# A change to a kernel

A Trainium2 kernel in raw Bass for eight cores. Each change is traced through the code before it is run; then its result is given, and at the end why.

## The inputs

From the reference program:

~~~python
D_MODEL = 1024
BATCH = 2
SEQ = 16384
DEPTH = 4
DEC_BATCH = 8
DEC_SEQ = 32
PAST_LEN = 4096
CHUNK = 64
D_MIX = D_MODEL
D_A = D_MIX // 2
N_A_HEADS = 4
A_HEAD_DIM = D_A // N_A_HEADS
GMLP_CHUNK = 128
D_B = D_MIX // 4
POOL_WINDOWS = (2, 4, 8, 16)
N_POOL_GROUPS = len(POOL_WINDOWS)
POOL_GROUP = D_B // N_POOL_GROUPS
POOL_HIST = max(POOL_WINDOWS) - 1
D_C = D_MIX - D_A - D_B
CONV_W = 3
CONV_HIST = CONV_W - 1
D_IN = 2 * D_A + D_B + 3 * D_C
D_FF = 11 * D_MODEL // 4
EPS = 1e-6
kernel_name = 'hybrid_stream_gmlp_pool_shortconv'
def setup_inputs(seed: int = 0) -> dict:
    key = jax.random.key(seed)
    ks = jax.random.split(key, 24)
    f32 = jnp.float32
    nrm = lambda k, s, sc: jax.random.normal(k, s, f32) * sc
    return {
        'x_prompt': nrm(ks[0], (BATCH, SEQ, D_MODEL), 1.0),
        'x_sample': nrm(ks[1], (DEC_BATCH, DEC_SEQ, D_MODEL), 1.0),
        'state_pool': nrm(ks[2], (DEPTH, DEC_BATCH, POOL_HIST, D_B), 1.0),
        'state_conv': nrm(ks[3], (DEPTH, DEC_BATCH, CONV_HIST, D_C), 1.0),
        'state_ffn_conv': nrm(ks[4], (DEPTH, DEC_BATCH, CONV_HIST, 2 * D_FF), 1.0),
        'norm1_g': 1.0 + nrm(ks[5], (DEPTH, D_MODEL), 0.02),
        'w_in': nrm(ks[6], (DEPTH, D_MODEL, D_IN), D_MODEL ** -0.5),
        'w_s': nrm(ks[7], (DEPTH, N_A_HEADS, GMLP_CHUNK, GMLP_CHUNK), 0.5 * GMLP_CHUNK ** -0.5),
        'b_s': 1.0 + nrm(ks[8], (DEPTH, N_A_HEADS, GMLP_CHUNK), 0.1),
        'w_pool': nrm(ks[9], (DEPTH, N_POOL_GROUPS, POOL_GROUP, POOL_GROUP), POOL_GROUP ** -0.5),
        'pool_scale': 1.0 + nrm(ks[10], (DEPTH, D_B), 0.1),
        'w_conv': nrm(ks[11], (DEPTH, CONV_W, D_C), CONV_W ** -0.5),
        'w_out': nrm(ks[12], (DEPTH, D_MIX, D_MODEL), D_MIX ** -0.5),
        'norm2_g': 1.0 + nrm(ks[13], (DEPTH, D_MODEL), 0.02),
        'w_up': nrm(ks[14], (DEPTH, D_MODEL, 2 * D_FF), D_MODEL ** -0.5),
        'w_fconv': nrm(ks[15], (DEPTH, CONV_W, 2 * D_FF), CONV_W ** -0.5),
        'b_fconv': nrm(ks[16], (DEPTH, 2 * D_FF), 0.02),
        'w_down': nrm(ks[17], (DEPTH, D_FF, D_MODEL), D_FF ** -0.5),
        'final_g': 1.0 + nrm(ks[18], (D_MODEL,), 0.02),
    }
~~~

## The kernel

This version passes the check below. Parts that the changes do not touch are left out, as marked.

~~~python
import numpy as np
import concourse.bass as bass
import concourse.mybir as mybir
from contextlib import ExitStack
from concourse.bass_utils import run_bass_kernel_spmd
F32 = mybir.dt.float32
BF16 = mybir.dt.bfloat16
F16 = mybir.dt.float16
ALU = mybir.AluOpType
AF = mybir.ActivationFunctionType
D = 1024
KC = 8
DEPTH = 4
DFF = 2816
NJ = 22
NCH = 44
# ... lines 17 to 20 left out
HALO = 384
GAP = 2
PX = 14
# ... lines 24 to 26 left out
NSLOT = 8
SLOT = KC * 256
# ... lines 29 to 45 left out
NCST = O_M01 + 2
class Tile:
    def __init__(self, idx, tok0, T, cut, last, out=None):
# ... lines 49 to 62 left out
        self.first = idx == 0
# ... lines 64 to 70 left out
    def n1(self, l):
        if self.first and l == 0:
# ... lines 73 to 84 left out
NFRONT = 4
NBACK = 2
LEAD = NJ - NBACK
NSH = 5
DN_ORDER = [(m, gi) for gi in range(2) for m in range(2)] + [(m, gi) for m in range(2, NSH) for gi in range(2)] + \
    [(m, gi) for gi in range(2) for m in range(NSH, KC)]
OUT_KS = [0, 1, 2, 3, 6, 7, 4, 5]
# ... lines 92 to 98 stand in the diff
def seven(n):
    return n >= DEPTH and n % DEPTH < DEPTH - 1
def npos(n):
    return P_DN + (len(DN_SEVEN) if seven(n) else 2 * KC)
FIRST = [0]
for _n in range(5 * DEPTH):
# ... lines 105 to 111 stand in the diff
    mid = t.D[l] + half
    todo = [(j, [(a0, a1)], 0) for j in range(NFRONT)] + [(j, [(b0, b1)], 1) for j in range(NFRONT)]
    todo += [(j, [(a0, mid), (mid, b1)], 1) for j in range(NFRONT, LEAD)]
    todo += [(j, [(a0, a1)], 0) for j in range(LEAD, NJ)] + [(j, [(b0, b1)], 1) for j in range(LEAD, NJ)]
    out, at, had = [], 0, {}
    for p, (j, cols, ui) in enumerate(todo):
        if len(cols) == 2:
# ... lines 119 to 122 left out
        before = [had[s] for s in spots if s in had]
# ... lines 124 to 130 left out
        self.at = at
# ... lines 132 to 134 left out
class Line:
    def __init__(self, eng):
        self.eng = eng
        self.past = {}
        self.dma_start = eng.dma_start
    def wait_ge(self, sem, value):
        if self.past.get(sem.name, 0) < value:
            self.past[sem.name] = value
            self.eng.wait_ge(sem, value)
PE_SEMS = ["pin", "pv", "pu", "pmix", "pgate", "ppool", "pout", "pn", "pup", "pdn"]
ACT_SEMS = ["hist", "keep", "acc", "p", "seed", "vt", "vf", "u", "qc", "saved", "yp", "sq", "ln", "rs", "ev", "ups", "silu",
# ... lines 146 to 152 stand in the diff
    for _ in range(2):
        nc, counts = program(counts)
    return nc
def program(known):
    nc = bass.Bass("TRN2", target_bir_lowering=False)
    tiles = TILES
    TMAX = max(t.T for t in tiles)
# ... lines 160 to 162 left out
    def din(name, shape):
        return nc.dram_tensor(name, list(shape), F32, kind="ExternalInput").ap()
    def dout(name, shape):
        return nc.dram_tensor(name, list(shape), F32, kind="ExternalOutput").ap()
    xT = din("xT", [128, KC, NTOK + GAP + SAMP])
    cst_d = din("cst", [128, NCST])
# ... lines 169 to 181 left out
    w_dn_d = din("w_dn_r", [DEPTH, KC, 2, 128, BLK])
    seven_d = nc.dram_tensor("w_seven", [DEPTH - 1, KC // 2, 128, 7 * BLK], F16, kind="Internal").ap()
# ... lines 184 to 191 left out
    cst = sb("cst_t", [128, NCST], F32)
# ... lines 193 to 197 left out
    ring = sb("ring", [128, NSLOT, SLOT], BF16)
    xbuf = [sb("m_x0", [128, KC, TMAX], F32), sb("m_x1", [128, KC, T1], F32)]
# ... lines 200 to 208 left out
    fix = sb("fix", [128, DEPTH * NCH, 2], F32)
# ... lines 210 to 243 left out
    s_hid = cv.skip([128, NJ, TW], F16)
    s_f = [[cv.skip([128, 2, FW], F32) for _ in range(NF)] for _ in range(2)]
    s_end = cv.skip([128, 3, 448], F16)
    ub = (cv.top + 63) // 64 * 64
    cv.t = sb("union", [128, ub // 4], F32)
    u_b, vt, P, A1, A2, acc, Q, d_b = [cv.view(s) for s in (s_u, s_vt, s_P, s_A1, s_A2, s_acc, s_Q, s_d)]
    hid_t = cv.view(s_hid)
    first_sq = cv.view((s_hid[0], [128, KC, 512], BF16))
    end_t = cv.view(s_end)
# ... lines 253 to 259 stand in the diff
    nq = [cv.t[:, nqo + i * SQW:nqo + (i + 1) * SQW] for i in range(6)]
    ycf = ycat_t[:].rearrange("p a b -> p (a b)").bitcast(F32)
    yq = [ycf[:, i * SQW:(i + 1) * SQW] for i in range(7)]
    xflat = xbuf[1][:].rearrange("p a b -> p (a b)")
    ioff = [0]
    def ix(n, dt=F32):
# ... lines 266 to 281 left out
    ps = nc.alloc_psum_tensor("ps", [128, 8, 512], F32)
    def C(off, n=1):
        return cst[:, off:off + n]
    S = {}
    value = {}
    steps = {}
    def up(name, *step):
        value[name] = value.get(name, 0) + 1
        steps[(name,) + step] = value[name]
        return S[name], 1
    def up16(name, *step):
        value[name] = value.get(name, 0) + 16
        steps[(name,) + step] = value[name]
        return S[name], 16
    def at(name, *step):
        return S[name], known[(name,) + step] if known else 1
    def slot(n, pos):
        i = FIRST[n] + pos
        return ("fast%d" if seven(n) and pos >= P_DN else "ring%d") % (i % NSLOT), i
    def wview(n, pos):
        return (ring16 if pos >= P_DN else ring)[:, (FIRST[n] + pos) % NSLOT, :]
    def freed_by(n, pos):
        if pos < P_V:
            return "pin", n, 1, pos, 1
        if pos < P_U:
            return "pv", n, tiles[n // DEPTH].chunks(n % DEPTH)[-1][0] // 128
        if pos < P_GB:
            return "pu", n, 2 * (pos - P_U) + 1, 1
        if pos < P_OUT:
            return "pgate", n, 1, 1
        if pos < P_UP:
            return "pout", n, 1, 2 * (pos - P_OUT) + 1
        if pos < P_DN:
            pl = plan_of(tiles[n // DEPTH], n % DEPTH)
            return "pup", n, max(p for p, it in enumerate(pl) if it[0] == pos - P_UP), 1
        if seven(n):
            return ("pdn", n) + DN_SEVEN[pos - P_DN]
        return "pdn", n, 1, (pos - P_DN) // 2
    def w_source(n, pos):
# ... lines 321 to 329 left out
        if pos < P_DN:
            return w_up_d[l, pos - P_UP]
        if seven(n):
            c, q = DN_SEVEN[pos - P_DN]
            return seven_d[l, q][:, LEFT[c] * BLK:(LEFT[c] + 1) * BLK]
        return w_dn_d[l, (pos - P_DN) // 2, (pos - P_DN) % 2]
    def w_place(n, pos):
        return wview(n, pos)[:, 0:BLK] if pos >= P_DN else wview(n, pos)
    def sums(t, i):
        w = (t.T - t.D[0]) // 2
        if i < NPAIR - 1:
# ... lines 341 to 390 left out
    def dn_norm(n, gi):
        return ("n1", n + 1, gi) if n % DEPTH < DEPTH - 1 else ("nf", n // DEPTH, gi)
# ... lines 393 to 396 left out
    for t in tiles[:-1]:
        held[t.idx] = [("st%d" % (2 * t.idx % 4 + gi), 2 * t.idx + gi + 1) for gi in range(2)]
    def tensor_program(eng):
# ... lines 400 to 427 left out
        def h1_half(t, l, n, i, k):
            if t.first and l == 0 or i < 2:
                pe.wait_ge(*at("h", "n1", n, i, k))
        def mixer(t, l, n):
            T = t.T
            halves = t.halves(l)
            def project(gi, s_, j, steps_):
# ... lines 435 to 439 left out
                pe.wait_ge(*at(*slot(n, P_IN + s_)))
# ... lines 441 to 447 left out
            def v_chunk(t0, L):
# ... lines 449 to 451 left out
                for half in range(2):
                    pe.wait_ge(*at(*slot(n, P_V + half)))
                if t.first and l == 0:
# ... lines 455 to 481 left out
            for m in range(4):
                wv = wview(n, P_U + m // 2).rearrange("p (t k m) -> p t k m", t=2, k=KC)
                for gi, (c0, c1) in enumerate(halves):
                    b = take("u", n, m, gi)
                    bank_of["pu", n, m, gi] = b
                    pe.wait_ge(*at(*slot(n, P_U + m // 2)))
# ... lines 488 to 491 left out
            for gi, (q0, q1) in enumerate(halves):
                pieces = [(cs, max(cs, q0), min(cs + 128, q1)) for cs in range(q0 // 128 * 128, q1, 128)]
                banks = [take("ya", n, gi, hd) for hd in range(4)]
                pe.wait_ge(*at("prep", "bias"))
                o_ = l * BSW
                for hd in range(4):
# ... lines 498 to 500 left out
                    while i < len(pieces):
# ... lines 502 to 506 left out
                        elif a > cs or e_ < cs + 128:
# ... lines 508 to 522 left out
                pe.wait_ge(*at("prep", "mask"))
                for cs, a, e_ in pieces:
                    pe.wait_ge(*at("vt", n, cs // 128))
                for hd in range(4):
                    b = banks[hd]
                    for pi, (cs, a, e_) in enumerate(pieces):
# ... lines 529 to 537 left out
                for j in range(2):
                    b = take("yg", n, gi, j)
                    bank_of["pgate", n, gi, j] = b
                    pe.wait_ge(*at(*slot(n, P_GB)))
# ... lines 542 to 544 left out
                for j in range(2):
                    b = take("yp", n, gi, j)
                    bank_of["ppool", n, gi, j] = b
                    pe.wait_ge(*at("wp"))
# ... lines 549 to 553 left out
                for m in range(KC):
# ... lines 555 to 557 left out
                    pe.wait_ge(*at(*slot(n, P_OUT + m // 2)))
                    for i, k in enumerate(OUT_KS):
# ... lines 560 to 567 left out
        def ffn(t, l, n):
            lag = up_lag(t, l)
            done = 0
            for p, (j, cols, ui, fi, fh, _) in enumerate(plan_of(t, l)):
# ... lines 572 to 574 left out
                for t_ in range(2):
# ... lines 576 to 578 left out
                    for i, (a, e_) in enumerate(cols):
# ... lines 580 to 582 left out
                        pe.wait_ge(*at(*slot(n, P_UP + j)))
                        if a == 0:
                            if not t.first:
# ... lines 586 to 597 left out
            for p, (j, cols, ui, fi, fh, _) in enumerate(plan_of(t, l)):
# ... lines 599 to 605 left out
        def down(t, l, n, last_hid):
            opened = {}
            def part(m, gi, ka, kb):
# ... lines 609 to 613 left out
                for k in range(ka, kb):
                    wv = wview(n, P_DN + 2 * m + k % 2)
                    pe.wait_ge(*at(*slot(n, P_DN + 2 * m + k % 2)))
# ... lines 617 to 621 left out
            for g, (m, gi) in enumerate(DN_ORDER):
                if (m, gi) == (NSH + 1, 1):
                    ones(dn_norm(n, 0))
                if m == 0:
                    part(0, gi, 0, LEAD)
                    part(1, gi, 0, LEAD)
                part(m, gi, LEAD if m < 2 else 0, NJ)
                if l == DEPTH - 1 and not t.last and g in (0, 2):
                    ones(("n1", n + 1, g // 2))
        def down_seven(t, l, n, last_hid):
            w = (t.T - t.D[l]) // 2
            where = {}
# ... lines 634 to 640 stand in the diff
                pe.wait_ge(*at(*slot(n, P_DN + DN_SEVEN.index((c, q)))))
                wv = wview(n, P_DN + DN_SEVEN.index((c, q)))
                if c == 2:
                    pe.wait_ge(*at("p1", n, q))
                if c == 3:
                    pe.wait_ge(*at("xpart" if q < 2 else "xd", n, q, 22))
                if c == 4:
                    pe.wait_ge(*at("xd" if q < 2 else "xpart", n, q, 22))
                for i in range(ia, ib):
                    if c == 1:
                        pe.wait_ge(*at("hid", n, last_hid[2 * i, 0]))
                    elif c == 2:
                        pe.wait_ge(*at("hid", n, last_hid[2 * i + 1, 0]))
                    elif c == 3:
                        pe.wait_ge(*at("hid", n, last_hid[2 * i + 1, 1]))
                    elif c == 5:
                        pe.wait_ge(*at("mixv" if i == NPAIR - 1 else "mixp", n, i, 1))
                    elif c == 6:
                        pe.wait_ge(*at("mixv", n, i, 2))
                    elif c == 7:
                        pe.wait_ge(*at("mixv" if i == NPAIR - 1 else "mixp", n, i, 3))
                    else:
                        pe.wait_ge(*at("mixv", n, i, 4))
                    if (c, q, i) == (5, 3, 5):
                        ones(dn_norm(n, 0))
                    mm = eng.matmul(ps[:, b, 0:w], wv[:, i * 128:(i + 1) * 128], right(t, c, i), start=c in (1, 5, 6, 7) and i == 0,
                                    stop=i == NPAIR - 1,
                                    skip_group_check=c in (2, 3, 4))
                if ib == NPAIR:
# ... lines 670 to 678 stand in the diff
            org[0] = t.base
            for l in range(DEPTH):
                mixer(t, l, t.idx * DEPTH + l)
                ffn(t, l, t.idx * DEPTH + l)
        ones(("nf", len(tiles) - 1, 1))
    def scalar_program(eng):
# ... lines 685 to 687 left out
        def square(nid, k, m=None):
            x = xbuf[tile_of(nid).idx % 2]
# ... lines 690 to 704 left out
            emptied[place] = ("add",) + nid + (k,) if k < KC - 2 else sum_step(nid)
            eng.activation(out=scratch(nid, si), in_=x[:, m, a:e_], func=AF.Square).then_inc(*up("sq", *nid, k))
        def root(nid):
            a, e_ = span(nid)
            act.wait_ge(*at("cst"))
# ... lines 710 to 714 left out
        def direct(nid, buf, off, step):
            x = xbuf[0]
            a, e_ = span(nid)
            for k in range(0, KC, step):
                if k == 0:
                    act.wait_ge(*at(*{0: ("xa",), 2: ("xc",), 1: ("xe",)}[nid[2]]))
                if k == 4 and nid[2] == 0:
                    act.wait_ge(*at("xb"))
                sq = eng.activation(out=buf[:, k, off:off + e_ - a], in_=x[:, k, a:e_], func=AF.Square)
            sq.then_inc(*up("dsa", *nid))
        def mixer(t, l, n):
# ... lines 726 to 728 left out
            if n:
                act.wait_ge(*at("pdn", n - 1, *((3, 3) if seven(n - 1) else (1, KC - 1))))
                if not t.first:
# ... lines 732 to 735 left out
            if not t.first:
                act.wait_ge(*at("keep", n - DEPTH))
# ... lines 738 to 743 left out
            def take_p(gi, j):
# ... lines 745 to 748 left out
                ins = eng.activation(out=P[:, j, 16 + c0:16 + e_], in_=ps[:, b, 0:e_ - c0], func=AF.Copy)
                if e_ < c1:
                    ins = eng.activation(out=P[:, j, 16 + PX + e_:16 + PX + c1], in_=ps[:, b, e_ - c0:c1 - c0], func=AF.Copy)
                ins.then_inc(*up("p", n, gi, j))
            def take_v(t0, L):
# ... lines 754 to 757 left out
                if t.last and L < 128:
                    if l:
                        act.wait_ge(*at("vst", l - 1))
# ... lines 761 to 811 left out
            for m in range(4):
                for gi, (c0, c1) in enumerate(halves):
# ... lines 814 to 816 left out
            for gi, (q0, q1) in enumerate(halves):
# ... lines 818 to 826 left out
        def ffn(t, l, n):
# ... lines 828 to 840 left out
            for p, (j, cols, ui, fi, fh, before) in enumerate(plan):
                np_, w = len(cols), cols[0][1] - cols[0][0]
                if p == 2 * NFRONT and not t.last:
                    act.wait_ge(*at("h", "n2", n, 1, KC - 1))
                    eng.activation(out=hhist[:, l, :, :], in_=h[:, :, T:T + 2], func=AF.Copy).then_inc(*up("keep", n))
# ... lines 846 to 871 left out
            for g, (m, gi) in enumerate(DN_ORDER):
                if (m, gi) == (NSH + 1, 1):
                    root(dn_norm(n, 0))
# ... lines 875 to 877 left out
                square(dn_norm(n, gi), m)
        def down_seven(t, l, n):
            w = (t.T - t.D[l]) // 2
            def first(q):
# ... lines 882 to 884 left out
            def summed(gi, k):
                m = SUM_ORDER[gi][k]
                act.wait_ge(*at("xd", n, m // 2, 10 * (m % 2 + 1) + gi + 1))
                square(dn_norm(n, gi), k, m)
            for q in range(2):
                first(q)
            for gi, k in ((0, 0), (1, 0), (0, 1), (1, 1), (1, 2), (0, 2), (1, 3), (0, 3)):
                summed(gi, k)
            for q in range(2, 4):
                act.wait_ge(*at("u2", n, q - 2))
                first(q)
# ... lines 896 to 898 left out
            root(dn_norm(n, 0))
            for k in range(5, KC):
                summed(1, k)
        eng.dma_start(out=xbuf[0][:, 4:8, 96:tiles[0].cin[0]], in_=xT[:, 4:8, 96:tiles[0].cin[0]]).then_inc(*up16("xb"))
# ... lines 903 to 910 left out
    def vector_program(eng):
        dve = Line(eng)
        def scale(nid, ka, kb):
            a, e_ = span(nid)
            t = tile_of(nid)
            x = xbuf[t.idx % 2]
            dve.wait_ge(*at("rs", *nid))
            for k in range(ka, kb):
                if nid == ("n1", 0, 1) and k == 0:
                    dve.wait_ge(*at("xe",))
                if nid == ("n1", 0, 2) and k == 0:
                    dve.wait_ge(*at("xc"))
# ... lines 923 to 932 left out
        def finish_sum(nid):
# ... lines 934 to 936 left out
            eng.tensor_tensor(out=pair, in0=pair, in1=last, op=ALU.add).then_inc(*up("pp", *nid))
            dve.wait_ge(*at("add", *nid, KC - 3))
            dve.wait_ge(*at("pp", *nid))
            eng.tensor_tensor(out=accb[:, acc_at[nid], 0:n], in0=total(nid), in1=pair, op=ALU.add).then_inc(*up("sumv", *nid))
        def masks():
# ... lines 942 to 947 left out
            eng.tensor_tensor(out=wsC[:], in0=wsCf[0:LC], in1=maskC[0:LC].rearrange("p (a b) -> p a b", a=1).broadcast_to([LC, nm, LC]),
                              op=ALU.mult).then_inc(*up("prep", "mask"))
            dve.wait_ge(*at("ie"))
            eng.tensor_copy(out=bsh, in_=bsf).then_inc(*up("prep", "b0"))
            dve.wait_ge(*at("prep", "b0"))
            eng.tensor_tensor(out=bsr, in0=bsf, in1=bsh, op=ALU.subtract).then_inc(*up("prep", "b1"))
            dve.wait_ge(*at("prep", "b1"))
            eng.tensor_scalar(out=bsf, in0=bsh, scalar1=C(O_M01), scalar2=None, op0=ALU.mult).then_inc(*up("prep", "b2"))
            dve.wait_ge(*at("prep", "b2"))
            eng.scalar_tensor_tensor(out=bs2[:], in0=bsr, scalar=C(O_M01 + 1), in1=bsf, op0=ALU.mult,
                                     op1=ALU.add).then_inc(*up("prep", "bias"))
        def sample_rows():
            wf = cst[:, O_WF:O_WF + DEPTH * NCH * 3].rearrange("p (c t) -> p c t", t=3)
            nn = DEPTH * NCH
            dve.wait_ge(*at("if"))
            eng.tensor_tensor(out=fix[:], in0=sffn, in1=wf[:, :, 0:1].broadcast_to([128, nn, 2]), op=ALU.mult).then_inc(*up("prep", "f0"))
            eng.tensor_tensor(out=ftmp, in0=sffn[:, :, 1:2], in1=wf[:, :, 1:2], op=ALU.mult).then_inc(*up("prep", "f1"))
            dve.wait_ge(*at("prep", "f1"))
            eng.tensor_tensor(out=fix[:, :, 0:1], in0=fix[:, :, 0:1], in1=ftmp, op=ALU.add).then_inc(*up("prep", "fix"))
        def mixer(t, l, n):
# ... lines 968 to 970 left out
            x = xbuf[t.idx % 2]
            def product(gi, j):
                c0, c1 = (Q0, t.cin[l]) if gi == 0 else (t.cin[l], T)
                dve.wait_ge(*at("acc", n, gi, j))
                dve.wait_ge(*at("pin", n, gi, 1, j))
                eng.tensor_tensor(out=Q[:, j, 2 + c0:2 + c1], in0=ps[:, bank_of["pin", n, gi, 1, j], 0:c1 - c0], in1=acc[:, j, c0:c1],
                                  op=ALU.mult).then_inc(*up("q", n, gi, j))
            lag = in_lag(t, l)
            for g in range(6):
                if g == lag:
                    for nid in late_norm(n):
                        scale(nid, 0, KC)
                if g in (2, 3):
                    product(0, g - 2)
            if n == 0:
# ... lines 986 to 993 stand in the diff
                wc = O_WCV + (l * 2 + j) * 3
                dve.wait_ge(*at("qc", n, j))
                if t.last:
                    dve.wait_ge(*at("seed", n, 1))
                eng.scalar_tensor_tensor(out=acc[:, j, M:T], in0=Q[:, j, 1 + M:1 + T], scalar=C(wc + 1), in1=acc[:, j, M:T], op0=ALU.mult,
                                         op1=ALU.add).then_inc(*up("conv", n, j, 0))
                dve.wait_ge(*at("conv", n, j, 0))
                eng.scalar_tensor_tensor(out=acc[:, j, M:T], in0=Q[:, j, M:T], scalar=C(wc), in1=acc[:, j, M:T], op0=ALU.mult,
                                         op1=ALU.add).then_inc(*up("conv", n, j, 1))
            dve.wait_ge(*at("saved", n, 0))
            dve.wait_ge(*at("conv", n, 1, 1))
            for j in range(2):
                for half in range(2):
# ... lines 1007 to 1009 left out
                    for (a, e_, o) in ([(M, s0, 0), (s0, T, PX)] if t.last else [(M, T, 0)]):
                        ins = eng.scalar_tensor_tensor(out=d_b[p0:p1, j, a:e_], in0=src[p0:p1, j, 16 + o + a:16 + o + e_],
                                                       scalar=cst[p0:p1, O_INVW + j:O_INVW + j + 1],
                                                       in1=P[p0:p1, j, 16 + o + a:16 + o + e_], op0=ALU.mult, op1=ALU.subtract)
                    if t.first:
                        a0 = 16 + HALO
                        ins.then_inc(*up("dif", n, j, half, 0))
                        dve.wait_ge(*at("dif", n, j, half, 0))
                        dve.wait_ge(*at("pool", n, 3))
                        eng.tensor_tensor(out=src[p0:p1, j, a0:a0 + 16], in0=src[p0:p1, j, a0:a0 + 16],
                                          in1=cst[p0:p1, O_INVC + 16 * j:O_INVC + 16 * j + 16],
                                          op=ALU.mult).then_inc(*up("dif", n, j, half, 1))
                        dve.wait_ge(*at("dif", n, j, half, 1))
                        ins = eng.tensor_tensor(out=d_b[p0:p1, j, HALO:HALO + 16], in0=src[p0:p1, j, a0:a0 + 16],
                                                in1=P[p0:p1, j, a0:a0 + 16], op=ALU.subtract)
                    ins.then_inc(*up("dif", n, j, half))
            for gi, (q0, q1) in enumerate(halves):
# ... lines 1027 to 1031 left out
                for j in range(2):
                    if t.last:
                        dve.wait_ge(*at("vst", l))
# ... lines 1035 to 1038 left out
                for m in range(KC):
# ... lines 1040 to 1043 left out
                    eng.tensor_tensor(out=x[:, m, q0:q1], in0=ps[:, bank_of["pout", n, gi, m], 0:q1 - q0], in1=x[:, m, q0:q1],
                                      op=ALU.add).then_inc(*up("xo", n, gi, m))
                finish_sum(("n2", n, gi))
        def ffn(t, l, n):
            x = xbuf[t.idx % 2]
            plan = plan_of(t, l)
            lag = up_lag(t, l)
            for p, (j, cols, ui, fi, fh, _) in enumerate(plan):
# ... lines 1052 to 1054 left out
                for t_ in range(2):
                    b, c = bank_of["pup", n, p, t_], t_ * NJ + j
                    wo = O_WF + (l * NCH + c) * 3
                    buf = fscr[t_][fi][:, fh:fh + np_, 0:w]
                    dve.wait_ge(*at("ev", n, p, t_))
                    eng.scalar_tensor_tensor(out=buf, in0=ps[:, b:b + np_, 1:w + 1], scalar=C(wo + 1), in1=buf, op0=ALU.mult,
                                             op1=ALU.add).then_inc(*up("tap", n, p, t_, 1))
# ... lines 1062 to 1070 stand in the diff
                        for i_ in range(i):
                            mix(t, n, i_)
                    mix(t, n, i)
            if seven(n):
# ... lines 1075 to 1080 stand in the diff
                    scale(dn_norm(n, 0), 0, KC)
# ... lines 1082 to 1087 stand in the diff
                    finish_sum(dn_norm(n, gi))
                    if gi == 0 and t.first and l < DEPTH - 1 and t.V[l + 1] < HALO:
                        a0 = t.V[l + 1]
                        eng.tensor_scalar(out=x[:, :, a0:HALO], in0=x[:, :, a0:HALO], scalar1=C(O_FLAG), scalar2=None,
                                          op0=ALU.mult).then_inc(*up("flag", n))
                        dve.wait_ge(*at("flag", n))
        def mix(t, n, i):
# ... lines 1095 to 1097 left out
            eng.tensor_tensor(out=t2, in0=b22, in1=t1, op=ALU.subtract).then_inc(*up("mixv", n, i, 2))
            dve.wait_ge(*at("mixv", n, i, 2))
            eng.tensor_tensor(out=t4, in0=b21, in1=t2, op=ALU.subtract).then_inc(*up("mixv", n, i, 4))
        def mix_all(t, n, i, p):
# ... lines 1102 to 1104 left out
            eng.tensor_tensor(out=t3, in0=b22, in1=t1, op=ALU.subtract).then_inc(*up("mixv", n, i, 3))
            dve.wait_ge(*at("mixv", n, i, 3))
            eng.tensor_tensor(out=t1, in0=t1, in1=b11, op=ALU.subtract).then_inc(*up("mixv", n, i, 1))
            dve.wait_ge(*at("mixv", n, i, 1))
            eng.tensor_tensor(out=t2, in0=b22, in1=t1, op=ALU.subtract).then_inc(*up("mixv", n, i, 2))
            dve.wait_ge(*at("mixv", n, i, 2))
            eng.tensor_tensor(out=t4, in0=b21, in1=t2, op=ALU.subtract).then_inc(*up("mixv", n, i, 4))
        def down_seven(t, l, n, x):
            w = (t.T - t.D[l]) // 2
            def grow(q, part, c, name="xd"):
# ... lines 1115 to 1121 left out
                eng.tensor_tensor(out=x[:, m, c0:c1], in0=ps[:, bank_of["pdn", n, c, q], 0:w], in1=x[:, m, c0:c1],
                                  op=ALU.add).then_inc(*up(name, n, q, part))
            def second(q):
# ... lines 1125 to 1128 left out
                eng.tensor_tensor(out=fscr[0][1][:, q % 2, 0:w], in0=ps[:, bank_of["pdn", n, 6, q], 0:w], in1=fscr[0][0][:, q % 2, 0:w],
                                  op=ALU.add).then_inc(*up("u2", n, q))
# ... lines 1131 to 1145 left out
            for q in range(2, 4):
                grow(q, 21, 4)
            finish_sum(dn_norm(n, 0))
            for q in range(2, 4):
                grow(q, 22, 5)
            scale(dn_norm(n, 0), 0, KC)
# ... lines 1152 to 1165 stand in the diff
        eng.memset(ones_b[:], 1.0).then_inc(*up("init", "ones"))
        nid = ("n1", 0, 0)
        a, e_ = span(nid)
        for k in range(1, KC, 2):
            dve.wait_ge(*at("xa" if k < 4 else "xb"))
            ins = eng.tensor_tensor(out=first_sq[:, k, 0:e_ - a], in0=xbuf[0][:, k, a:e_], in1=xbuf[0][:, k, a:e_], op=ALU.mult)
        ins.then_inc(*up("dsv", *nid))
        dve.wait_ge(*at("cst"))
# ... lines 1174 to 1180 left out
    def gpsimd_program(eng):
        pool = Line(eng)
        def load(i):
            if i >= len(WHERE):
                return
            n, pos = WHERE[i]
# ... lines 1187 to 1193 stand in the diff
        def add(nid, k):
            s = total(nid)
            if 1 <= k < KC - 2:
                pool.wait_ge(*at("sq", *nid, k))
                if k > 1:
                    pool.wait_ge(*at("add", *nid, k - 1))
                eng.tensor_tensor(out=s, in0=s, in1=scratch(nid, square_at[nid, k]), op=ALU.add).then_inc(*up("add", *nid, k))
        def mixer(t, l, n):
            F = t.F[l]
            W = 16 + t.T + t.px
            for s_ in range(3):
                refill(n, P_IN + s_)
# ... lines 1206 to 1209 left out
            eng.tensor_tensor(out=A1[:, :, F + 1:W], in0=P[:, :, F + 1:W], in1=P[:, :, F:W - 1], op=ALU.add).then_inc(*up("pool", n, 0))
            pool.wait_ge(*at("pool", n, 0))
            eng.tensor_tensor(out=A2[:, :, F + 3:W], in0=A1[:, :, F + 3:W], in1=A1[:, :, F + 1:W - 2], op=ALU.add).then_inc(*up("pool", n, 1))
            pool.wait_ge(*at("pool", n, 1))
            eng.tensor_tensor(out=A1[:, 1, F + 7:W], in0=A2[:, 1, F + 7:W], in1=A2[:, 1, F + 3:W - 4], op=ALU.add).then_inc(*up("pool", n, 2))
            pool.wait_ge(*at("pool", n, 2))
            eng.tensor_tensor(out=A2[:, 1, F + 15:W], in0=A1[:, 1, F + 15:W], in1=A1[:, 1, F + 7:W - 8], op=ALU.add).then_inc(*up("pool", n, 3))
            for pos in range(P_V, P_GB):
                refill(n, pos)
            for gi in range(2):
                if gi == 1:
                    refill(n, P_GB)
                for m in range(KC):
                    add(("n2", n, gi), m)
                    if gi == 1 and m % 2 == 1:
                        refill(n, P_OUT + m // 2)
        def ffn(t, l, n):
# ... lines 1227 to 1239 left out
            def mix(i):
                b11, b12, b21, b22 = parts(t, i)
                t2, t3, t4 = sums(t, i)
                if i == 0 and l == 0:
                    for st in held[t.idx - 1]:
                        pool.wait_ge(*at(*st))
                for p_ in range(len(plan)):
                    if plan[p_][0] in (2 * i, 2 * i + 1):
                        pool.wait_ge(*at("hid", n, p_))
                eng.tensor_tensor(out=t3, in0=b22, in1=b12, op=ALU.subtract).then_inc(*up("mixp", n, i, 3))
                pool.wait_ge(*at("mixp", n, i, 3))
# ... lines 1251 to 1259 stand in the diff
                        if p == 2 * NFRONT:
                            for i in range(NFRONT // 2):
                                mix(i)
                        elif p > 2 * NFRONT and plan[p - 1][0] % 2 and len(plan[p - 1][1]) == 2:
                            mix(plan[p - 1][0] // 2)
                if np_ == 2 and crossing:
                    nid, k = crossing.pop(0)
                    add(nid, k)
                    if k == KC - 1:
# ... lines 1269 to 1271 left out
                        eng.tensor_tensor(out=pair, in0=pair, in1=end, op=ALU.add).then_inc(*up("add", *nid, KC - 2))
                        pool.wait_ge(*at("add", *nid, KC - 2))
                        eng.tensor_tensor(out=accb[:, acc_at[nid], 0:w1], in0=total(nid), in1=pair, op=ALU.add).then_inc(*up("sump", *nid))
                if last and ui == 1:
                    a0 = t.T - SAMP - cols[-1][0]
                    for t_ in range(2):
                        buf = fscr[t_][fi][:, fh + np_ - 1, a0:a0 + 2]
                        pool.wait_ge(*at("prep", "fix"))
                        pool.wait_ge(*at("tap", n, p, t_))
                        eng.tensor_tensor(out=buf, in0=buf, in1=fix[:, l * NCH + t_ * NJ + j, :], op=ALU.add).then_inc(*up("fixed", n, p, t_))
                if ui == 1:
                    refill(n, P_UP + j)
            gate(len(plan) - 1)
            if seven(n):
                x = xbuf[t.idx % 2]
                def spread(q, part):
# ... lines 1288 to 1292 left out
                    eng.tensor_tensor(out=x[:, m, c0:c1], in0=x[:, m, c0:c1], in1=fscr[0][1][:, q % 2, 0:c1 - c0],
                                      op=ALU.add).then_inc(*up("xu", n, q, part))
                for q0 in (0, 2):
                    for q, part in ((q0, 22), (q0 + 1, 22), (q0, 12), (q0, 21), (q0 + 1, 12), (q0 + 1, 21)):
                        spread(q, part)
                    if q0 == 0:
                        for pos in range(12):
# ... lines 1300 to 1308 stand in the diff
                if gi == 1:
# ... lines 1310 to 1323 stand in the diff
        eng.dma_start(out=wpool[:], in_=wpool_d).then_inc(*up16("wp"))
        for i in range(5, NSLOT):
            load(i)
        for t in tiles:
            org[0] = t.base
            for l in range(DEPTH):
                mixer(t, l, t.idx * DEPTH + l)
                ffn(t, l, t.idx * DEPTH + l)
    def sync_program(eng):
        sp = Line(eng)
        def store(dst, src):
            i = nst[0] % 4
            nst[0] += 1
            eng.dma_start(out=dst, in_=src).then_inc(*up16("st%d" % i, nst[0]))
            return "st%d" % i, nst[0]
        def load_x(t):
            x = xbuf[t.idx % 2]
            for i, (c0, c1) in enumerate([(0, t.cin[0]), (t.cin[0], t.T)]):
                for st in held.get(t.idx - 2, []):
                    sp.wait_ge(*at(*st))
# ... lines 1344 to 1349 stand in the diff
            a, e_ = max(c0, HALO if t.first else 0), min(c1, t.nreal)
            o0 = t.tok0 + a - HALO
            step = 2 if t.last and gi == 1 else KC
            for k in range(0, KC, step):
                sp.wait_ge(*at("fin", "nf", t.idx, gi, k + step - 1))
                store(yT_d[:, k:k + step, o0:o0 + e_ - a], x[:, k:k + step, a:e_])
# ... lines 1356 to 1358 left out
        eng.dma_start(out=xbuf[0][:, 0:4, 96:ca], in_=xT[:, 0:4, 96:ca]).then_inc(*up16("xa"))
        eng.dma_start(out=cst[:], in_=cst_d).then_inc(*up16("cst"))
        eng.dma_start(out=xbuf[0][:, :, 0:96], in_=xT[:, :, 0:96]).then_inc(*up16("xc"))
        eng.dma_start(out=xbuf[0][:, :, ca:tiles[0].T], in_=xT[:, :, ca:tiles[0].T]).then_inc(*up16("xe",))
        for pos in (3, 4):
            sp.wait_ge(*at(*slot(0, pos)))
        for i_, (dst, src) in zip("abcdefgh", [
                (wsTf, wsT_d), (maskt, mask_d), (wsCf[0:LC], wsC_d), (maskC[0:LC], maskC_d), (bsf, bs2_d), (sffn, sffn_d),
                (pso[:, :, 1, :, :], spool_d), (qso[:, :, 1, :, :], sconv_d)]):
            eng.dma_start(out=dst, in_=src).then_inc(*up16("i" + i_))
        for t in tiles:
            for l in range(DEPTH):
                n = t.idx * DEPTH + l
                if l == 0 and t.idx:
# ... lines 1373 to 1391 stand in the diff
            save_y(t, 0)
        nlast = NLAY - 1
        sp.wait_ge(*at("saved", nlast, 1))
        eng.dma_start(out=o_pool, in_=pso[:]).then_inc(*up16("misc", 0))
        eng.dma_start(out=o_conv, in_=qso[:]).then_inc(*up16("misc", 1))
        sp.wait_ge(*at("ups", nlast, NCH - 1))
        eng.dma_start(out=o_ffn, in_=upst[:]).then_inc(*up16("misc", 2))
        save_y(tiles[-1], 1)
        for i in range(4):
            sp.wait_ge(S["st%d" % i], value["st%d" % i])
        sp.wait_ge(*at("misc", 2))
        sp.wait_ge(*at("vst", DEPTH - 1))
    turn = 0
    for n in range(NLAY):
# ... lines 1406 to 1409 left out
        seq += [dn_norm(n, 0), dn_norm(n, 1)]
# ... lines 1411 to 1413 left out
    with ExitStack() as es:
        for n_ in PE_SEMS + ACT_SEMS + DVE_SEMS + POOL_SEMS + DMA_SEMS:
            S[n_] = es.enter_context(nc.semaphore(n_))
# ... lines 1417 to 1438 left out
def prep_shared(inp):
# ... lines 1440 to 1454 left out
    sh["w_dn_r"] = np.ascontiguousarray(wd).reshape(DEPTH, KC, 2, 128, BLK)
# ... lines 1456 to 1478 left out
    wp = f("w_pool")
    wpb = np.zeros((128, DEPTH, 2, 128), np.float32)
    for j in range(2):
        for half in range(2):
            wpb[half * 64:(half + 1) * 64, :, j, half * 64:(half + 1) * 64] = wp[:, 2 * j + half].transpose(1, 0, 2)
# ... lines 1484 to 1509 left out
def run(inp):
# ... lines 1511 to 1516 left out
    sp = np.asarray(inp["state_pool"], np.float32)
# ... lines 1518 to 1522 left out
    for c in range(8):
# ... lines 1524 to 1531 left out
        m["cst"] = prep_cst(inp, i == 0)
        spool = np.zeros((128, DEPTH, 2, 16), np.float32)
        spool[:, :, :, 1:] = sp[:, c].reshape(DEPTH, 15, 2, 128).transpose(3, 0, 2, 1)
# ... lines 1535 to 1568 left out
~~~

## The check

Each version is built for the chip and then run in the instruction-level simulator with its race detector on. The run must end, and the outputs must be finite and agree with the reference within bounds. A version can fail by a data race, a semaphore race, a deadlock, NaN or inf, wrong values, a read of memory that it has not written, or a refusal by the build. The simulator fills memory that was never written with NaN and refuses most reads of bytes that still belong to an earlier tile.

## Change 1, to the kernel above

~~~diff
--- before.py
+++ after.py
@@ -92,7 +92,7 @@
 P_IN, P_V, P_U, P_GB, P_OUT, P_UP, P_DN = 0, 3, 5, 7, 8, 12, 34
 NPAIR = NJ // 2
 BLK = NPAIR * 128
-A11, A12, A22, S1, S2, S3, S4, A21 = range(8)
+A11, A12, A22, S1, S2, S3, S4 = range(7)
 LEFT = {1: A11, 2: A12, 3: S4, 4: A22, 5: S1, 6: S2, 7: S3}
 DN_SEVEN = [(1, 0), (1, 1), (5, 0), (5, 1), (6, 0), (6, 1), (2, 0), (7, 0), (2, 1), (7, 1), (3, 0), (4, 0), (3, 1), (4, 1),
             (1, 2), (1, 3), (6, 2), (6, 3), (2, 2), (7, 2), (2, 3), (7, 3), (4, 2), (4, 3), (5, 2), (5, 3), (3, 2), (3, 3)]
@@ -105,7 +105,7 @@
     FIRST.append(FIRST[-1] + npos(_n))
 WHERE = [(_n, _p) for _n in range(5 * DEPTH) for _p in range(npos(_n))]
 SUM_ORDER = {0: [0, 2, 1, 3, 4, 6, 5, 7], 1: [1, 3, 0, 2, 5, 7, 4, 6]}
-PREP = [(DEPTH // 4 + q // 7, q % 7 * 4, q // 4, q % 4) for q in range(4 * (DEPTH - 1))]
+BLEND_AT = {-1: (0, 1), 7: (2,), 11: (3,)}
 def plan_of(t, l):
     (a0, a1), (b0, b1) = t.outs(l)
     half = (t.T - t.D[l]) // 2
@@ -146,7 +146,7 @@
             "dsa", "p1"]
 DVE_SEMS = ["init", "dsv", "prep", "q", "conv", "dif", "ya", "yg", "xo", "xd", "pp", "sumv", "h", "tap", "fin", "flag", "mixv", "blend", "xpart", "u2"]
 POOL_SEMS = ["pool", "add", "sump", "hid", "fixed", "mixp", "xu"]
-DMA_SEMS = ["ring%d" % i for i in range(NSLOT)] + ["fast%d" % i for i in range(NSLOT)] + ["cst", "wp", "xa", "xb", "xc", "xe", "xl0", "xl1", "vst", "misc", "raw", "put"] + \
+DMA_SEMS = ["ring%d" % i for i in range(NSLOT)] + ["fast%d" % i for i in range(NSLOT)] + ["cst", "wp", "xa", "xb", "xc", "xe", "xl0", "xl1", "vst", "misc", "kept", "put"] + \
     ["i" + c for c in "abcdefgh"] + ["st%d" % i for i in range(4)]
 def build():
     counts = {}
@@ -253,7 +253,7 @@
     ring16 = ring[:].bitcast(F16)
     sums_t = [xb[:].rearrange("p a b -> p (a b)").bitcast(F16)[:, 0:3 * (NPAIR - 1) * 448].rearrange(
         "p (s i c) -> p s i c", s=3, i=NPAIR - 1) for xb in xbuf]
-    stage = xbuf[1][:].rearrange("p a b -> p (a b)").bitcast(F16)[:, 0:8 * BLK].rearrange("p (b c) -> p b c", b=8)
+    stage = xbuf[1][:].rearrange("p a b -> p (a b)").bitcast(F16)[:, 0:8 * BLK].rearrange("p (a b c) -> p a b c", a=2, b=4)
     org = [0]
     u_b, P, A1, A2, acc, Q, d_b, hid, ycat = [Cols(b_, org) for b_ in (u_b, P, A1, A2, acc, Q, d_b, hid_t, ycat_t)]
     fscr = [[cv.view(s) for s in row] for row in s_f]
@@ -634,7 +634,7 @@
             def product(c, q, ia, ib):
                 if ia == 0 and c in (1, 5, 6, 7):
                     where[c, q] = take(*{1: ("xd", n, q, 11), 5: ("xd", n, q, 12), 6: ("u2", n, q), 7: ("xd", n, q, 21)}[c])
-                elif c in (2, 3, 4):
+                elif ia == 0:
                     where[c, q] = where[{2: 1, 3: 5, 4: 7}[c], q]
                 b = where[c, q]
                 bank_of["pdn", n, c, q] = b
@@ -670,9 +670,12 @@
                     mm.then_inc(*up("pdn", n, c, q))
             for c, q in DN_SEVEN[:4]:
                 product(c, q, 0, NPAIR - 1)
-            for c, q in DN_SEVEN[:4]:
+            for c, q in DN_SEVEN[:2]:
                 product(c, q, NPAIR - 1, NPAIR)
-            for c, q in DN_SEVEN[4:]:
+            product(*DN_SEVEN[4], 0, NPAIR - 1)
+            for c, q in DN_SEVEN[2:5]:
+                product(c, q, NPAIR - 1, NPAIR)
+            for c, q in DN_SEVEN[5:]:
                 product(c, q, 0, NPAIR)
         direct(("n1", 0, 0), first_sq, 0)
         for t in tiles:
@@ -986,8 +989,6 @@
                 scale(("n1", 0, 2), 0, KC)
                 scale(("n1", 0, 1), 0, KC)
                 masks()
-            if n == 1:
-                sample_rows()
             for j in range(2):
                 product(1, j)
             for j in range(2):
@@ -1062,9 +1063,6 @@
                     dve.wait_ge(*at("tap", n, p, t_, 1))
                     eng.scalar_tensor_tensor(out=buf, in0=ps[:, b:b + np_, 0:w], scalar=C(wo), in1=buf, op0=ALU.mult,
                                              op1=ALU.add).then_inc(*up("tap", n, p, t_))
-                for k, (l_, p_, lw, q) in enumerate(PREP):
-                    if t.first and (l, p) == (l_, p_ + 3):
-                        blend(k)
                 if seven(n) and p >= 2 * NFRONT + 3 and p % 2 and p < len(plan) - 1:
                     i = (p - 3 - NFRONT) // 2
                     if i == NFRONT // 2:
@@ -1075,6 +1073,12 @@
                 mix_all(t, n, NPAIR - 1, len(plan) - 1)
                 down_seven(t, l, n, x)
                 return
+            sums_too = t.first and l < DEPTH - 1
+            if sums_too:
+                if l == 0:
+                    sample_rows()
+                for q in BLEND_AT[-1]:
+                    blend(l, q)
             for g, (m, gi) in enumerate(DN_ORDER):
                 c0, c1 = dn_cols(n, gi)
                 if (m, gi) == (NSH + 1, 1):
@@ -1082,6 +1086,9 @@
                 dve.wait_ge(*at("pdn", n, gi, m))
                 eng.tensor_tensor(out=x[:, m, c0:c1], in0=ps[:, bank_of["pdn", n, gi, m], 0:c1 - c0], in1=x[:, m, c0:c1],
                                   op=ALU.add).then_inc(*up("xd", n, gi, m))
+                if sums_too:
+                    for q in BLEND_AT.get(g, ()):
+                        blend(l, q)
                 if l == DEPTH - 1 and not t.last and g in (0, 2):
                     scale(("n1", n + 1, g // 2), 0, KC)
                 if m == KC - 1:
@@ -1152,14 +1159,19 @@
             for q in range(2, 4):
                 grow(q, 12, 3)
             finish_sum(dn_norm(n, 1))
-        def blend(k):
-            dve.wait_ge(*at("raw", k))
-            eng.tensor_tensor(out=stage[:, S1], in0=stage[:, A21], in1=stage[:, A22], op=ALU.add).then_inc(*up("blend", k, 1))
-            eng.tensor_tensor(out=stage[:, S3], in0=stage[:, A11], in1=stage[:, A21], op=ALU.subtract).then_inc(*up("blend", k, 3))
-            dve.wait_ge(*at("blend", k, 1))
-            eng.tensor_tensor(out=stage[:, S2], in0=stage[:, S1], in1=stage[:, A11], op=ALU.subtract).then_inc(*up("blend", k, 2))
-            dve.wait_ge(*at("blend", k, 2))
-            eng.tensor_tensor(out=stage[:, S4], in0=stage[:, A12], in1=stage[:, S2], op=ALU.subtract).then_inc(*up("blend", k, 4))
+        def blend(n, q):
+            for pos in range(P_DN + 4 * q, P_DN + 4 * q + 4):
+                dve.wait_ge(*at(*slot(n, pos)))
+            if n or q > 1:
+                dve.wait_ge(*at("put", *divmod(4 * n + q - 2, 4)))
+            a11, a12, a21, a22 = [w_place(n, P_DN + 4 * q + b) for b in range(4)]
+            s1, s2, s3, s4 = [stage[:, q % 2, b] for b in range(4)]
+            eng.tensor_tensor(out=s1, in0=a21, in1=a22, op=ALU.add).then_inc(*up("blend", n, q, 1))
+            eng.tensor_tensor(out=s3, in0=a11, in1=a21, op=ALU.subtract).then_inc(*up("blend", n, q, 3))
+            dve.wait_ge(*at("blend", n, q, 1))
+            eng.tensor_tensor(out=s2, in0=s1, in1=a11, op=ALU.subtract).then_inc(*up("blend", n, q, 2))
+            dve.wait_ge(*at("blend", n, q, 2))
+            eng.tensor_tensor(out=s4, in0=a12, in1=s2, op=ALU.subtract).then_inc(*up("blend", n, q, 4))
         eng.memset(phist[:], 0.0)
         eng.memset(qhist[:], 0.0)
         eng.memset(hhist[:], 0.0).then_inc(*up("init", "hist"))
@@ -1187,7 +1199,11 @@
             if seven(n) and pos >= P_DN:
                 return
             if i >= NSLOT:
-                pool.wait_ge(*at(*freed_by(*WHERE[i - NSLOT])))
+                n_, pos_ = WHERE[i - NSLOT]
+                pool.wait_ge(*at(*freed_by(n_, pos_)))
+                if n_ < DEPTH - 1 and pos_ >= P_DN:
+                    pool.wait_ge(*at("blend", n_, (pos_ - P_DN) // 4, 4))
+                    pool.wait_ge(*at("kept", n_, (pos_ - P_DN) // 4))
             eng.dma_start(out=w_place(n, pos), in_=w_source(n, pos)).then_inc(*up16(*slot(n, pos)))
         def refill(n, pos):
             load(FIRST[n] + pos + NSLOT)
@@ -1251,9 +1267,6 @@
                 eng.tensor_tensor(out=b12, in0=b12, in1=b11, op=ALU.subtract).then_inc(*up("mixp", n, i, 1))
             for p, (j, cols, ui, fi, fh, _) in enumerate(plan):
                 np_, w = len(cols), cols[0][1] - cols[0][0]
-                for k, (l_, p_, lw, q) in enumerate(PREP):
-                    if t.first and (l, p) == (l_, p_):
-                        fetch(k, lw, q)
                 if p:
                     gate(p - 1)
                     if seven(n):
@@ -1300,9 +1313,15 @@
                             refill(n, P_DN + pos)
                         for gi, k in ((0, 0), (1, 0), (0, 1), (1, 1), (1, 2), (0, 2), (1, 3), (0, 3)):
                             add(dn_norm(n, gi), k)
-                for gi, k in ((0, 4), (0, 5), (0, 6), (0, 7), (1, 4), (1, 5), (1, 6), (1, 7)):
-                    add(dn_norm(n, gi), k)
-                for pos in range(12, len(DN_SEVEN)):
+                add(dn_norm(n, 0), 4)
+                for pos in range(12, 22):
+                    refill(n, P_DN + pos)
+                add(dn_norm(n, 0), 5)
+                for pos in range(22, 26):
+                    refill(n, P_DN + pos)
+                for k in (4, 5):
+                    add(dn_norm(n, 1), k)
+                for pos in range(26, len(DN_SEVEN)):
                     refill(n, P_DN + pos)
                 return
             for g, (m, gi) in enumerate(DN_ORDER):
@@ -1310,14 +1329,6 @@
                     refill(n, P_DN + 2 * m)
                     refill(n, P_DN + 2 * m + 1)
                 add(dn_norm(n, gi), m)
-        def fetch(k, lw, q):
-            if k:
-                pool.wait_ge(*at("put", k - 1))
-            else:
-                pool.wait_ge(*at("prep", "fix"))
-            for b, m, par in ((A11, 2 * q, 0), (A12, 2 * q, 1), (A21, 2 * q + 1, 0), (A22, 2 * q + 1, 1)):
-                ins = eng.dma_start(out=stage[:, b], in_=w_dn_d[lw, m, par])
-                ins.then_inc(*up16("raw", k))
         pool.wait_ge(*at("xa"))
         for i in range(5):
             load(i)
@@ -1344,6 +1355,14 @@
                 if t.idx > 1:
                     sp.wait_ge(*at("pdn", (t.idx - 1) * DEPTH + DEPTH - 2, 3, 3))
                 eng.dma_start(out=x[:, :, c0:c1], in_=xT[:, :, t.tok0 + c0:t.tok0 + c1]).then_inc(*up16("xl%d" % i, t.idx))
+        def keep(n, q):
+            for b, pos in ((A11, 0), (A12, 1), (A22, 3)):
+                sp.wait_ge(*at(*slot(n, P_DN + 4 * q + pos)))
+                eng.dma_start(out=seven_d[n, q][:, b * BLK:(b + 1) * BLK], in_=w_place(n, P_DN + 4 * q + pos)).then_inc(*up16("kept", n, q))
+        def put(n, q):
+            sp.wait_ge(*at("blend", n, q, 4))
+            sp.wait_ge(*at("blend", n, q, 3))
+            eng.dma_start(out=seven_d[n, q][:, S1 * BLK:], in_=stage[:, q % 2].rearrange("p b c -> p (b c)")).then_inc(*up16("put", n, q))
         def save_y(t, gi):
             x = xbuf[t.idx % 2]
             c0, c1 = t.outs(DEPTH - 1)[gi]
@@ -1373,19 +1392,23 @@
                     save_y(tiles[t.idx - 1], 1)
                 if l == DEPTH - 1 and not t.last:
                     if t.first:
-                        sp.wait_ge(*at("put", len(PREP) - 1))
+                        sp.wait_ge(*at("put", DEPTH - 2, 3))
                     load_x(tiles[t.idx + 1])
                 if t.last:
                     sp.wait_ge(*at("vf", n))
                     eng.dma_start(out=o_v[:, l, :], in_=vf[t.T - t.chunks(l)[-1][0] - SAMP:t.T - t.chunks(l)[-1][0], :]).then_inc(
                         *up16("vst", l))
-                for k, (l_, p_, lw, q) in enumerate(PREP):
-                    if t.first and l_ == l:
-                        sp.wait_ge(*at("blend", k, 3))
-                        sp.wait_ge(*at("blend", k, 4))
-                        eng.dma_start(out=seven_d[lw, q], in_=stage[:, 0:7].rearrange("p b c -> p (b c)")).then_inc(*up16("put", k))
+                if t.first and l < DEPTH - 1:
+                    keep(n, 0)
+                    keep(n, 1)
+                    put(n, 0)
+                    put(n, 1)
+                    for q in (2, 3):
+                        keep(n, q)
+                        put(n, q)
                 if seven(n):
-                    sp.wait_ge(*at("put", len(PREP) - 1))
+                    sp.wait_ge(*at("put", l, 3))
+                    sp.wait_ge(*at("kept", l, 3))
                     for pos in range(P_DN, npos(n)):
                         sp.wait_ge(*at(*freed_by(*WHERE[FIRST[n] + pos - NSLOT])))
                         eng.dma_start(out=w_place(n, pos), in_=w_source(n, pos)).then_inc(*up16(*slot(n, pos)))
~~~

### Trace

1. The hunks, in the diff's order.
   - A21 goes; S1..S4 stay 3..6. PREP is replaced by `BLEND_AT = {-1: (0, 1), 7: (2,), 11: (3,)}`. Semaphore `raw` becomes `kept`.
   - `stage` keeps its 8*BLK float16 in xbuf[1], now as two buffers of four blocks.
   - PE `down_seven`: `elif ia == 0`, and product (6,0) is opened before the first four products close.
   - DVE: `sample_rows()` moves from n == 1 to the end of the n == 0 up phase. `blend(k)` becomes `blend(n, q)`, reading ring slots.
   - Pool: `load` gains waits on `blend` and `kept`, the adds and refills of the seven path are reordered, and `fetch` goes.
   - SP: new `keep` and `put`, new waits, and a new issue order in the layer loop.

2. Block layout. `(pos - P_DN) // 2` is m and `% 2` the parity, so 4q..4q+3 are A11, A12, A21, A22 of row pair q. `keep` pairs `(A11, 0), (A12, 1), (A22, 3)` with columns 0, 1, 2, and `put` writes from S1*BLK = 3*BLK four blocks s1, s2, s3, s4. That is the `LEFT` numbering, 7*BLK in total. The formulas are the old ones. `w_place` gives the float16 view for these positions. SP's copies are float16 to float16, so no cast is asked of HWDGE. The layout holds.

3. Stage size and overlay. 8 * 1408 * 2 = 22528 bytes per partition, as before. The old `fetch` waited for ("prep","fix") before its first stage write. Is that order lost? `sample_rows()` now runs on DVE just before `blend(0, 0)`, also on DVE. The final `fix` add reads ftmp, and a later DVE write follows it; a wait for a later DVE increment, such as the one for `blend`'s step 1, covers the add. Its RAW step f1 is waited. `masks` ran earlier on the same queue. The placement of sffn and ftmp is in left-out lines; a DVE write behind such a wait is covered wherever they lie, while `s1` and `s3` of `blend(0, 0)`, which come before it, rest on where ftmp lies. `load_x(tiles[1])` waits for ("put", 2, 3), the total of all puts.

4. Deadlock in the plain down phase, layer 0. Up refills for j = 14..21 load down positions 0..7, waiting only on `pup`, so blends 0 and 1 can start before g = 0. Pool at g = 2 refills positions 0 and 1 (loads 8, 9), waiting for `pdn`, ("blend",0,0,4) and ("kept",0,0). At g = 3 it loads 10, 11; at g = 5 and g = 7 it loads 12..15 with q = 1. `blend(0, 2)` after g = 7 needs 8..11, which do not depend on it. `blend(0, 3)` after g = 11 needs 12..15, loaded behind blend 1. Refills of m = 4 (g = 9) and m = 5 (g = 13) need blend 2; m = 6, 7 (g = 14, 15) need blend 3. Each is reachable, and SP's keep 0, keep 1, put 0, put 1, keep 2, put 2, keep 3, put 3 follows the same direction. No cycle.

5. Ring reuse. New readers of slots are `blend` and `keep`. The load that overwrites waits for blend's step 4, which counts steps 1, 3 and 2 as well, and for `kept` of that q. For n_ = 0..2 only, which matches `t.first and l < DEPTH - 1`. Reading before the load lands is closed by the slot waits in both. What remains is whether the `kept` wait means what it says.

6. `kept`, with numbers. Each `keep` issues three DMAs, each `.then_inc(*up16("kept", n, q))`. keep(0,0) records 48, keep(0,1) 96. Between them SP waits only for `slot(n, P_DN + 4 * q + pos)`, that is loads of positions 4, 5, 7. Those loads replace up-weight slots and wait on `pup`, so nothing makes keep(0,1) wait for keep(0,0) to finish. All six DMAs may be in flight on one semaphore. Pool meanwhile waits `kept` >= 48 before loading position 8 over position 0.
   Can other increments meet it? Yes: 48 may be reached with engine completions of keep(0,1) while an engine of keep(0,0) has not finished. The Trainium skill's DMA page says exactly this of two DMAs in flight on one semaphore, and that completion is not FIFO per issuing engine. The pool DMA may then overwrite bytes that keep(0,0) still reads. Does another wait order it? The accompanying `pdn` and ("blend",0,0,4) waits come from PE and DVE, neither of which waits for `kept`. Nothing closes this.

7. `put`, with numbers. put(0,0) records 16, put(0,1) 32. SP issues put(0,1) after ("blend",0,1,4), and `blend(0, 1)` skips its put wait because `n or q > 1` is false. So both puts may be in flight. `blend(0, 2)` waits `divmod(0, 4)` = (0,0), value 16, before overwriting stage[0]. put(0,1)'s increments can stand in for missing ones of put(0,0). The same holds for `blend(0, 3)`, which waits (0,1) = 32 with put(0,2) possibly in flight. The removed version chained these: `fetch` waited for `put` k-1, `blend` for `raw` k, and the put for `blend` k, so one was in flight at a time. This is a second instance of the same fault.

8. Remaining waits on these semaphores. ("put", 2, 3) is a grand total and safe. ("kept", l, 3) at n >= 4 comes after the pool has waited for later values and the tile has moved on, so it adds nothing. `blend` increments come from one in-order engine.

9. PE. `product(*DN_SEVEN[4], 0, NPAIR - 1)` opens (6,0), waiting ("mixv", n, i, 2) for i < 10. `mix` produces those inside the up phase. Five groups are open, each from its own `take`, and `take` itself is left out. At ia = 10 no branch fires and `where` is already set. For c = 2, 3, 4 ia is always 0. Consistent.

10. Pool, seven path. Positions 12..21 are refilled before add (0,5); real loads begin at 20, waiting on PE (2,3) and (7,3). Does PE need add (0,5) by then? `finish_sum(dn_norm(n, 0))` needs it, and its users are `ones` in (5,3), position 25, and grow 22, behind (3,2) at 26. Both lie later. Refill 25 needs (5,3), whose `ones` needs only add (0,5), already issued. Adds (1,4), (1,5) need xd 22, after `finish_sum`, and precede refill 26. Adds with k = 6, 7 did nothing. No cycle in the printed lines.

11. Weighing. Layout, overlay, ring waits and queue order come out sound. The faults are the shared counters: `kept` 48 is met first, at Pool's load of position 8 in layer 0, and `put` 16 follows at `blend(0, 2)`. Both are intermediate waits on a semaphore with a later DMA already in flight, present by construction and independent of values. A data race on the ring or stage would be its consequence and ranks second. The forecast is a semaphore race, with residual doubt only over whether the simulator treats one queue's DMAs as ordered.

Verdict before the run: it fails with a semaphore race (chance of passing: 12 in 100).

### Result

The version failed with a semaphore race.

~~~text
SemaphoreRace: Pool (I-51456) waits for semaphore $182 kept >= 48, which can be met by SP (I-57130) (incremented it to 16), SP (I-57132) (incremented it to 32), SP (I-57134) (incremented it to 48) and also by SP (I-57136) (incremented it to 64), SP (I-57138) (incremented it to 80), SP (I-57140) (incremented it to 96): on hardware the wait may pass after either.
~~~

## Trying a fix

Steps 6 and 7 found this fault. Pool's `kept >= 48` before position 8 counts keep(0,0), I-57130 to I-57134; keep(0,1), I-57136 to I-57140, is unordered. `put` has the same slip. Each needs one counter per parity of q, with final waits covering both.

~~~diff
--- before.py
+++ after.py
@@ -147,5 +147,5 @@
 DVE_SEMS = ["init", "dsv", "prep", "q", "conv", "dif", "ya", "yg", "xo", "xd", "pp", "sumv", "h", "tap", "fin", "flag", "mixv", "blend", "xpart", "u2"]
 POOL_SEMS = ["pool", "add", "sump", "hid", "fixed", "mixp", "xu"]
-DMA_SEMS = ["ring%d" % i for i in range(NSLOT)] + ["fast%d" % i for i in range(NSLOT)] + ["cst", "wp", "xa", "xb", "xc", "xe", "xl0", "xl1", "vst", "misc", "kept", "put"] + \
+DMA_SEMS = ["ring%d" % i for i in range(NSLOT)] + ["fast%d" % i for i in range(NSLOT)] + ["cst", "wp", "xa", "xb", "xc", "xe", "xl0", "xl1", "vst", "misc", "kept0", "kept1", "put0", "put1"] + \
     ["i" + c for c in "abcdefgh"] + ["st%d" % i for i in range(4)]
 def build():
@@ -1164,5 +1164,5 @@
                 dve.wait_ge(*at(*slot(n, pos)))
             if n or q > 1:
-                dve.wait_ge(*at("put", *divmod(4 * n + q - 2, 4)))
+                dve.wait_ge(*at("put%d" % (q % 2), *divmod(4 * n + q - 2, 4)))
             a11, a12, a21, a22 = [w_place(n, P_DN + 4 * q + b) for b in range(4)]
             s1, s2, s3, s4 = [stage[:, q % 2, b] for b in range(4)]
@@ -1204,5 +1204,5 @@
                 if n_ < DEPTH - 1 and pos_ >= P_DN:
                     pool.wait_ge(*at("blend", n_, (pos_ - P_DN) // 4, 4))
-                    pool.wait_ge(*at("kept", n_, (pos_ - P_DN) // 4))
+                    pool.wait_ge(*at("kept%d" % ((pos_ - P_DN) // 4 % 2), n_, (pos_ - P_DN) // 4))
             eng.dma_start(out=w_place(n, pos), in_=w_source(n, pos)).then_inc(*up16(*slot(n, pos)))
         def refill(n, pos):
@@ -1359,9 +1359,9 @@
             for b, pos in ((A11, 0), (A12, 1), (A22, 3)):
                 sp.wait_ge(*at(*slot(n, P_DN + 4 * q + pos)))
-                eng.dma_start(out=seven_d[n, q][:, b * BLK:(b + 1) * BLK], in_=w_place(n, P_DN + 4 * q + pos)).then_inc(*up16("kept", n, q))
+                eng.dma_start(out=seven_d[n, q][:, b * BLK:(b + 1) * BLK], in_=w_place(n, P_DN + 4 * q + pos)).then_inc(*up16("kept%d" % (q % 2), n, q))
         def put(n, q):
             sp.wait_ge(*at("blend", n, q, 4))
             sp.wait_ge(*at("blend", n, q, 3))
-            eng.dma_start(out=seven_d[n, q][:, S1 * BLK:], in_=stage[:, q % 2].rearrange("p b c -> p (b c)")).then_inc(*up16("put", n, q))
+            eng.dma_start(out=seven_d[n, q][:, S1 * BLK:], in_=stage[:, q % 2].rearrange("p b c -> p (b c)")).then_inc(*up16("put%d" % (q % 2), n, q))
         def save_y(t, gi):
             x = xbuf[t.idx % 2]
@@ -1393,5 +1393,6 @@
                 if l == DEPTH - 1 and not t.last:
                     if t.first:
-                        sp.wait_ge(*at("put", DEPTH - 2, 3))
+                        for q in (2, 3):
+                            sp.wait_ge(*at("put%d" % (q % 2), DEPTH - 2, q))
                     load_x(tiles[t.idx + 1])
                 if t.last:
@@ -1408,6 +1409,7 @@
                         put(n, q)
                 if seven(n):
-                    sp.wait_ge(*at("put", l, 3))
-                    sp.wait_ge(*at("kept", l, 3))
+                    for q in (2, 3):
+                        sp.wait_ge(*at("put%d" % (q % 2), l, q))
+                        sp.wait_ge(*at("kept%d" % (q % 2), l, q))
                     for pos in range(P_DN, npos(n)):
                         sp.wait_ge(*at(*freed_by(*WHERE[FIRST[n] + pos - NSLOT])))
~~~

keep(0,2) waits for a load into position 8, which Pool issues only after keep(0,0) has completed; the same chain links later pairs of one parity. put(n,q) follows a blend that waited for the previous put of its parity, so every uncounted increment is ordered. Two more semaphores are needed, likely within the 256 on the core, of which some are reserved. The main risk is a fault hidden so far, in the stage overlay, in `take` or in the reordered seven path, since those lines are partly left out. Chance of passing: 80 in 100.

The patched version passed the check.

The run confirms that separating the counters of `kept` and `put` by parity clears the race; the patched version was not run on a chip. It cures the fault: the batches stay in flight together, no engine waits for an earlier batch that it did not wait for before, and no part of the change is given up. The `put` half was never tested alone. The forecast's doubts over `take` and the stage overlay rested on left-out lines.

## Why change 1 failed

The rule that decides the case is on the DMA page of the Trainium skill: up to 16 engines count separately, completion is not FIFO per issuing engine, and a later DMA's increments can fill an intermediate count while an earlier DMA is unfinished. An increment that the wait does not count is safe when it is ordered after the wait or after the increments that the wait counts; those of `keep(0, 1)` are ordered after neither. The three DMAs of one `keep` may share a semaphore, because the wait counts all three. The chip is exposed too: Pool's load may overwrite bytes that `keep(0, 0)` still reads. No run shows such corruption.

`kept` is absent from the earlier kernel. There, `fetch` waited for `put` k - 1 and `blend` for `raw` k, so one batch was in flight.

The trace in hindsight. The forecast of a semaphore race was right, and step 6 decided it.

Step 8 is false in "after the pool has waited for later values": for l = 2, ("kept", 2, 3) is 12 * 48 = 576, the last value, so none is later.

Steps 1 and 9 misplace `product(*DN_SEVEN[4], 0, NPAIR - 1)`. The code first runs `DN_SEVEN[:2]` through their last pair, so three products are unfinished at that point, (5, 0), (5, 1) and (6, 0), and not five. Five banks are still taken, because the products with c = 2 go on in the banks of c = 1. In step 10 the order of the last two is that product (3, 2) waits for ("xd", n, 2, 22), so grow 22 comes before it; both still lie after position 21. None of these slips bears on the forecast.

The second fault, that of step 7, is not named in the message. The patched version lacks it: `"put%d" % (q % 2)` separates neighbours, and `blend(0, 2)` waits for `put0` before `put(0, 2)` can start.

Step 9 rested on the left-out `take`; the passing run, whose patch does not touch those lines, settles the deadlock doubts of steps 4, 9 and 10 for the simulator.

To carry over. When a change lets a second DMA batch start before the first is known to be complete, check every wait for an intermediate total on their shared semaphore. Each increment that such a wait does not count must be ordered after the wait or after the increments that it counts; otherwise give the batches separate semaphores or add that order. A wait that counts every increment in flight is safe.
